# Size of the shared working-tile pool in a two-layer retention and stick-breaking trunk kernel

A Trainium2 kernel in Tile, reviewed for correctness before it was run.

## The reference

~~~python
import jax, jax.numpy as jnp
from jax import lax
import numpy as np
D_MODEL = 1024
BATCH = 1
SEQ = 512
DEPTH = 2
RET_HEADS = 4
RET_DK = 128
RET_DV = 256
RET_QK = RET_HEADS * RET_DK
RET_V = RET_HEADS * RET_DV
RET_CHUNK = 128
ROPE_BASE = 10000.0
SB_HEADS = 8
SB_DH = 64
SB_W = SB_HEADS * SB_DH
SB_BLOCK = 128
FF = ((8 * D_MODEL + 3 * 256 - 1) // (3 * 256)) * 256
NORM_EPS = 1e-6
IN_SPLITS = (RET_QK, RET_QK, RET_V, RET_V, SB_W, SB_W, SB_W, D_MODEL, D_MODEL)
IN_COLS = sum(IN_SPLITS)
kernel_name = "hybrid_retention_stickbreaking_gated"
def _rmsnorm(x, g):
    x32 = x.astype(jnp.float32)
    y = x32 * lax.rsqrt(jnp.mean(x32 * x32, axis=-1, keepdims=True) + NORM_EPS)
    return (y * g.astype(jnp.float32)).astype(x.dtype)
def _split_cols(p):
    offs = np.cumsum(IN_SPLITS)[:-1].tolist()
    return jnp.split(p, offs, axis=-1)
def _rope(x):
    S, d = x.shape[1], x.shape[-1]
    half = d // 2
    pos = jnp.arange(S, dtype=jnp.float32)
    inv = 1.0 / (ROPE_BASE ** (jnp.arange(half, dtype=jnp.float32) / half))
    ang = pos[:, None] * inv[None, :]
    cos = jnp.cos(ang)[None, :, None, :]
    sin = jnp.sin(ang)[None, :, None, :]
    x32 = x.astype(jnp.float32)
    x1, x2 = x32[..., :half], x32[..., half:]
    return jnp.concatenate([x1 * cos - x2 * sin, x1 * sin + x2 * cos], axis=-1)
def _retention_chunkwise(q, k, v):
    B, S, H, DK = q.shape
    DV = v.shape[-1]
    C = RET_CHUNK
    N = S // C
    log_g = jnp.log1p(-jnp.exp2(-5.0 - jnp.arange(H, dtype=jnp.float32)))
    q = q.reshape(B, N, C, H, DK)
    k = k.reshape(B, N, C, H, DK)
    v = v.reshape(B, N, C, H, DV)
    i = jnp.arange(C, dtype=jnp.float32)
    diff = i[:, None] - i[None, :]
    dec = jnp.where(diff[None] >= 0,
                    jnp.exp(log_g[:, None, None] * jnp.maximum(diff, 0.0)[None]), 0.0)
    scores = jnp.einsum('bnihd,bnjhd->bnhij', q, k) * dec[None, None]
    o_intra = jnp.einsum('bnhij,bnjhe->bnihe', scores, v)
    k_dec = jnp.exp(log_g[:, None] * (C - 1.0 - i)[None, :])
    kv = jnp.einsum('bnjhd,hj,bnjhe->nbhde', k, k_dec, v)
    chunk_dec = jnp.exp(log_g * C)[None, :, None, None]
    def step(R, kv_n):
        return chunk_dec * R + kv_n, R
    _, R_prev = lax.scan(step, jnp.zeros((B, H, DK, DV), jnp.float32), kv)
    q_dec = jnp.exp(log_g[:, None] * (i + 1.0)[None, :])
    o_cross = jnp.einsum('bnihd,nbhde,hi->bnihe', q, R_prev, q_dec)
    return (o_intra + o_cross).reshape(B, S, H, DV)
def _head_norm(y):
    mu = jnp.mean(y, axis=-1, keepdims=True)
    var = jnp.mean(jnp.square(y - mu), axis=-1, keepdims=True)
    return (y - mu) * lax.rsqrt(var + NORM_EPS)
def _stick_breaking(q, k, v):
    B, S, H, d = q.shape
    scale = d ** -0.5
    outs = []
    for blk in range(S // SB_BLOCK):
        start, end = blk * SB_BLOCK, (blk + 1) * SB_BLOCK
        qb = q[:, start:end]
        kk = k[:, :end]
        vv = v[:, :end]
        z = jnp.einsum('bqhd,bkhd->bhqk', qb, kk).astype(jnp.float32) * scale
        q_pos = start + jnp.arange(SB_BLOCK)
        k_pos = jnp.arange(end)
        mask = (k_pos[None, :] < q_pos[:, None])[None, None]
        log_beta = jax.nn.log_sigmoid(z)
        log_one_minus = jnp.where(mask, jax.nn.log_sigmoid(-z), 0.0)
        suffix = lax.cumsum(log_one_minus, axis=3, reverse=True) - log_one_minus
        A = jnp.where(mask, jnp.exp(log_beta + suffix), 0.0)
        outs.append(jnp.einsum('bhqk,bkhd->bqhd', A.astype(v.dtype), vv))
    return jnp.concatenate(outs, axis=1)
def _mixer(h, w_in, w_ret_o, w_sb_o, w_out):
    B, S, _ = h.shape
    proj = jnp.einsum('bsd,df->bsf', h, w_in)
    rq, rk, rv, rg, sq, sk, sv, gr, gs = _split_cols(proj)
    rq = _rope(rq.reshape(B, S, RET_HEADS, RET_DK))
    rk = _rope(rk.reshape(B, S, RET_HEADS, RET_DK)) * (RET_DK ** -0.5)
    rv = rv.reshape(B, S, RET_HEADS, RET_DV).astype(jnp.float32)
    ret = _head_norm(_retention_chunkwise(rq, rk, rv)).reshape(B, S, RET_V).astype(h.dtype)
    ret = ret * jax.nn.silu(rg)
    ret = jnp.einsum('bsv,vd->bsd', ret, w_ret_o)
    sb = _stick_breaking(sq.reshape(B, S, SB_HEADS, SB_DH),
                         sk.reshape(B, S, SB_HEADS, SB_DH),
                         sv.reshape(B, S, SB_HEADS, SB_DH)).reshape(B, S, SB_W)
    sb = jnp.einsum('bsv,vd->bsd', sb, w_sb_o)
    merged = jax.nn.sigmoid(gr) * ret + jax.nn.sigmoid(gs) * sb
    return jnp.einsum('bsd,de->bse', merged, w_out)
def _swiglu(h, w_gate_up, w_down):
    gu = jnp.einsum('bsd,df->bsf', h, w_gate_up)
    g, u = gu[..., :FF], gu[..., FF:]
    return jnp.einsum('bsf,fd->bsd', jax.nn.silu(g) * u, w_down)
def setup_inputs(seed: int = 0) -> dict:
    key = jax.random.key(seed)
    ks = jax.random.split(key, 10)
    f32 = jnp.float32
    def w(k, shape, fan_in):
        return jax.random.normal(k, shape, f32) * (fan_in ** -0.5)
    return {
        "x": jax.random.normal(ks[0], (BATCH, SEQ, D_MODEL), f32),
        "norm_mix": 1.0 + 0.02 * jax.random.normal(ks[1], (DEPTH, D_MODEL), f32),
        "w_in": w(ks[2], (DEPTH, D_MODEL, IN_COLS), D_MODEL),
        "w_ret_o": w(ks[3], (DEPTH, RET_V, D_MODEL), RET_V),
        "w_sb_o": w(ks[4], (DEPTH, SB_W, D_MODEL), SB_W),
        "w_out": w(ks[5], (DEPTH, D_MODEL, D_MODEL), D_MODEL),
        "norm_ffn": 1.0 + 0.02 * jax.random.normal(ks[6], (DEPTH, D_MODEL), f32),
        "w_gate_up": w(ks[7], (DEPTH, D_MODEL, 2 * FF), D_MODEL),
        "w_down": w(ks[8], (DEPTH, FF, D_MODEL), FF),
        "norm_final": 1.0 + 0.02 * jax.random.normal(ks[9], (D_MODEL,), f32),
    }
def reference(x, norm_mix, w_in, w_ret_o, w_sb_o, w_out, norm_ffn, w_gate_up, w_down, norm_final):
    h = x
    for layer in range(DEPTH):
        hn = _rmsnorm(h, norm_mix[layer])
        h = h + _mixer(hn, w_in[layer], w_ret_o[layer], w_sb_o[layer], w_out[layer])
        hn = _rmsnorm(h, norm_ffn[layer])
        h = h + _swiglu(hn, w_gate_up[layer], w_down[layer])
    return _rmsnorm(h, norm_final)
_drawn_inputs = setup_inputs
def setup_inputs(seed=0):
    import zlib
    import numpy as np
    out = dict(_drawn_inputs(seed))
    spreads = {}
    factors = {'norm_ffn': 2.759, 'norm_final': 2.853}
    for name, (base, spread) in spreads.items():
        noise = np.random.default_rng([zlib.crc32(name.encode()), seed]).standard_normal(out[name].shape)
        drawn = base * np.exp(spread * noise) if base else spread * noise
        out[name] = __import__('jax').numpy.asarray(drawn.astype(out[name].dtype))
    for name, factor in factors.items():
        out[name] = (out[name] * factor).astype(out[name].dtype)
    return out
~~~

## The kernel before

This version deadlocked:

~~~text
DeadlockException: Deadlock detected!
Tile a_2030 (needed by I-2031, InstMatmult from kernel.py::290) is waiting for a slot of tag 'a' (without tag= or offset=, a tile's tag is its name) of pool 'psa' (bufs=4); all of that tag's slots are held by a_1994, a_2003, a_2012, a_2021.
Tile at_l_2000 (needed by I-2002, InstTensorTensor from kernel.py::180) is waiting for a slot of tag 'slot' of pool 'slots' (bufs=37); all of that tag's slots are held by at_h_1999, dec_1953, dec_1954, dec_1955, dec_1956, qk_1143, qk_1146, qk_1282, qk_1285, qk_833, qk_836, qk_980, qk_983, rg_1992, rqk_h_1945, rqk_h_1949, rqk_l_1946, rqk_l_1950, rs_y_298, sb_h_1011, sb_h_1373, sb_h_1763, sb_l_1012, sb_l_1374, sb_l_1764, sv_h_697, sv_h_701, sv_h_705, sv_h_709, sv_l_698, sv_l_702, sv_l_706, sv_l_710, z_1687, z_1700, z_1772, z_1785.
Tile g_2453 (needed by I-2454, InstMatmult from kernel.py::59) is waiting for a slot of tag 'g' (without tag= or offset=, a tile's tag is its name) of pool 'psg' (bufs=4); all of that tag's slots are held by g_2084, g_2189, g_2283, g_2359.
Tile whi_2687 (needed by I-2688, InstActivation from kernel.py::47) is waiting for a slot of tag 'whi' (without tag= or offset=, a tile's tag is its name) of pool 'wp' (bufs=3); all of that tag's slots are held by whi_2449, whi_2525, whi_2619.
[cut]
~~~

~~~python
from contextlib import ExitStack
import numpy as np
import concourse.bass as bass
import concourse.tile as tile
from concourse import mybir
from concourse._compat import with_exitstack
F32 = mybir.dt.float32
F32R = mybir.dt.float32r
I32 = mybir.dt.int32
BF16 = mybir.dt.bfloat16
AF = mybir.ActivationFunctionType
ALU = mybir.AluOpType
P = 128
D = 1024
T = 512
L = 2
KC = D // P
NT = T // P
RH, DK, DV = 4, 128, 256
SH, SD = 8, 64
FF = 2816
NF = FF // P
EPS = 1e-6
NEG = -1e30
ORDER = "S0 A0 B0 C0 S1 T0 A1 V0+B1 C1 S2 T1 A2 V1+B2 C2 S3 T2 A3 V2+B3 C3 -0 T3 V3"
DOWN = [(0, 8), (8, 15), (15, 22)]
class Trunk:
    def __init__(self, ctx, tc):
        self.tc, self.nc = tc, tc.nc
        pool = lambda name, bufs, **k: ctx.enter_context(tc.tile_pool(name=name, bufs=bufs, **k))
        self.const = pool("const", 1)
        self.xgp = pool("xgp", 1)
        self.wp = pool("wp", 3)
        self.low = pool("low", 17)
        self.rawp = pool("rawp", 3)
        self.res = pool("res", 1)
        self.sm = pool("sm", 2)
        self.slots = pool("slots", 37)
        self.psg = pool("psg", 4, space=bass.MemoryType.PSUM)
        self.psa = pool("psa", 4, space=bass.MemoryType.PSUM)
    def unit(self, src, n=1024):
        nc = self.nc
        raw = self.rawp.tile([P, 1024], F32, name="raw", tag="raw")
        with self.tc.issue_after(self.last_load):
            nc.sync.dma_start(out=raw[:, :n], in_=src)
        hi = self.wp.tile([P, 1024], F32R, name="whi", tag="whi")
        nc.scalar.activation(hi[:, :n], raw[:, :n], AF.Copy)
        lo = self.wp.tile([P, 1024], F32R, name="wlo", tag="wlo")
        nc.vector.tensor_tensor(out=lo[:, :n], in0=raw[:, :n], in1=hi[:, :n], op=ALU.subtract)
        return hi, lo
    def slot(self, name, dt=F32, low=False):
        return (self.low if low else self.slots).tile([P, T], dt, name=name, tag="low" if low else "slot")
    def bank(self):
        return self.psg.tile([P, T], F32, name="g", tag="g")
    def abank(self):
        return self.psa.tile([P, T], F32, name="a", tag="a")
    def mm3(self, out, ah, al, bh, bl, start, stop):
        mm = self.nc.tensor.matmul
        mm(out, lhsT=ah, rhs=bh, start=start, stop=False)
        mm(out, lhsT=ah, rhs=bl, start=False, stop=False)
        mm(out, lhsT=al, rhs=bh, start=False, stop=stop)
    def feature_tile(self, src, xs, ps=None, first=True, last=True, off=0):
        n = len(xs)
        hi, lo = self.unit(src, n * P) if not isinstance(src, tuple) else src
        if ps is None:
            ps = self.bank()
        for c, (xh, xl) in enumerate(xs):
            s = slice(off + c * P, off + (c + 1) * P)
            self.mm3(ps, hi[:, s], lo[:, s], xh, xl, first and c == 0, last and c == n - 1)
        return ps
    def token_tiles(self, srcs, xs, beside):
        ps = [self.bank() for _ in range(NT)]
        for u, src in enumerate(srcs):
            hi, lo = self.unit(src)
            for t in range(NT):
                for c in range(2):
                    xh, xl = xs[2 * u + c]
                    ts, s = slice(t * P, (t + 1) * P), slice(c * T, (c + 1) * T)
                    first, last = u == 0 and c == 0, u == KC // 2 - 1 and c == 1
                    self.mm3_swapped(ps[t], xh[:, ts], xl[:, ts], hi[:, s], lo[:, s], first, last)
            if u < len(srcs) - 1:
                beside()
        return ps
    def mm3_swapped(self, out, ah, al, bh, bl, start, stop):
        mm = self.nc.tensor.matmul
        mm(out, lhsT=ah, rhs=bh, start=start, stop=False)
        mm(out, lhsT=al, rhs=bh, start=False, stop=False)
        mm(out, lhsT=ah, rhs=bl, start=False, stop=stop)
    def rsqrt(self, v, new, on_act=False):
        nc = self.nc
        a, y = new("rs_a"), new("rs_y")
        yi = y.bitcast(I32)
        nc.vector.tensor_single_scalar(out=yi, in_=v.bitcast(I32), scalar=1, op=ALU.logical_shift_right)
        nc.vector.tensor_scalar(out=yi, in0=yi, scalar1=-1, scalar2=0x5F3759DF, op0=ALU.mult, op1=ALU.add)
        for _ in range(3):
            if on_act:
                nc.scalar.activation(a, y, AF.Square)
            else:
                nc.vector.tensor_tensor(out=a, in0=y, in1=y, op=ALU.mult)
            nc.vector.scalar_tensor_tensor(out=a, in0=a, scalar=-0.5, in1=v, op0=ALU.mult, op1=ALU.mult)
            nc.vector.scalar_tensor_tensor(out=y, in0=a, scalar=1.5, in1=y, op0=ALU.add, op1=ALU.mult)
        return y
    def rms_rows(self, acc, width, on_act=True):
        ps = self.abank()
        for i, part in enumerate(self.split(acc, "acc")):
            self.nc.tensor.matmul(ps, lhsT=self.onesr, rhs=part, start=i == 0, stop=i == 1)
        v = self.slot("rs_v")
        self.nc.vector.tensor_scalar(out=v, in0=ps, scalar1=1.0 / width, scalar2=EPS, op0=ALU.mult, op1=ALU.add)
        return self.rsqrt(v, self.slot, on_act)
    def rms_tokens(self, accs, width, ts=range(NT)):
        n = len(ts)
        ps = self.bank()
        for j, t in enumerate(ts):
            for i, acc in enumerate(accs):
                self.nc.tensor.matmul(ps[:, j : j + 1], lhsT=acc[:, t * P : (t + 1) * P], rhs=self.ones[:, 0:1], start=i == 0, stop=i == len(accs) - 1)
        v = self.sm.tile([P, NT], F32, name="rs_v", tag="rs_v")[:, :n]
        self.nc.vector.tensor_scalar(out=v, in0=ps[:, :n], scalar1=1.0 / width, scalar2=EPS, op0=ALU.mult, op1=ALU.add)
        return self.rsqrt(v, lambda name: self.sm.tile([P, NT], F32, name=name, tag=name)[:, :n])
    def start_norm(self, which):
        self.norm_col = which
        self.acc = None
        self.xs = []
    def feed(self, c, square=True):
        nc, x, g = self.nc, self.x[c], self.norms[:, self.norm_col * KC + c : self.norm_col * KC + c + 1]
        xh = self.xgp.tile([P, T], F32R, name=f"xh{c}", tag=f"xh{c}")
        nc.scalar.activation(xh, x, AF.Copy, scale=g)
        xl = self.xgp.tile([P, T], F32R, name=f"xl{c}", tag=f"xl{c}")
        nc.vector.scalar_tensor_tensor(out=xl, in0=x, scalar=g, in1=xh, op0=ALU.mult, op1=ALU.subtract)
        self.xs.append((xh, xl))
        if square:
            self.square(c)
    def load_start(self, xT, norms, wf):
        nc = self.nc
        self.first = {}
        self.tc.keep_in_program_order(nc.scalar.preload_act_table_set("natural_log_exp_and_others"))
        def load(t, src):
            self.last_load = self.tc.keep_in_program_order(nc.sync.dma_start(out=t, in_=src)).ins
        def half(i, k):
            raw, hi, lo = self.slot("raw"), self.slot("whi", F32R), self.slot("wlo", F32R)
            load(raw, wf[8 + i][:, k * T : (k + 1) * T])
            nc.scalar.activation(hi, raw, AF.Copy)
            nc.vector.tensor_tensor(out=lo, in0=raw, in1=hi, op=ALU.subtract)
            self.first[i, k] = hi, lo
        self.start_norm(0)
        nc.scalar.dma_start(out=self.norms, in_=norms)
        for c in range(KC):
            load(self.x[c], xT[c * P : (c + 1) * P, :])
            self.feed(c, square=False)
            if c % 4 == 0:
                half(0, c // 4)
                half(1, c // 4)
            elif c % 4 == 1:
                half(2, c // 4)
                half(3, c // 4)
        for c in range(KC):
            self.square(c)
    def first_tiles(self):
        ps = [self.bank() for _ in range(4)]
        for c, (xh, xl) in enumerate(self.xs):
            for i in range(4):
                hi, lo = self.first[i, c // 4]
                s = slice(c % 4 * P, (c % 4 + 1) * P)
                self.mm3(ps[i], hi[:, s], lo[:, s], xh, xl, c == 0, c == KC - 1)
            if c == 4:
                rb = self.rms_rows(self.acc, D, on_act=False)
        return ps, rb
    def square(self, c):
        nc, x = self.nc, self.x[c]
        if self.acc is None:
            self.acc = self.sm.tile([P, T], F32, name="acc", tag="acc", bufs=1)
            nc.scalar.activation(self.acc, x, AF.Square)
        else:
            sq = self.sm.tile([P, T], F32, name="sq", tag="sq", bufs=2)
            nc.scalar.activation(sq, x, AF.Square)
            nc.gpsimd.tensor_tensor(out=self.acc, in0=self.acc, in1=sq, op=ALU.add)
    def split(self, src, name, low=False):
        nc = self.nc
        h, l = self.slot(name + "_h", F32R, low), self.slot(name + "_l", F32R, low)
        nc.scalar.activation(h, src, AF.Copy)
        nc.vector.tensor_tensor(out=l, in0=src, in1=h, op=ALU.subtract)
        return h, l
    def mixer(self, wf, wt, wsb, wro, wout, tabs, dec):
        nc, xs, slot = self.nc, self.xs, self.slot
        if self.first:
            first, rb = self.first_tiles()
        else:
            first = [self.feature_tile(wf[8], xs)]
            rb = self.rms_rows(self.acc, D)
        def scaled(u, name):
            ps = self.feature_tile(wf[u], xs)
            t = slot(name)
            nc.vector.tensor_tensor(out=t, in0=ps, in1=rb, op=ALU.mult)
            return t
        s_q, s_k = [], []
        for i in range(4):
            ps = first[i] if i < len(first) else self.feature_tile(wf[8 + i], xs)
            t = slot("sq")
            if self.first:
                nc.scalar.activation(t, ps, AF.Copy)
                ps = t
            nc.vector.scalar_tensor_tensor(out=t, in0=ps, scalar=SD**-0.5, in1=rb, op0=ALU.mult, op1=ALU.mult)
            s_q.append(t)
        self.first = None
        for i in range(4):
            s_k.append(scaled(12 + i, "sk"))
        s_v = []
        cosr, sinr = slot("cosr"), slot("sinr")
        for i, t in enumerate((cosr, sinr)):
            nc.scalar.dma_start(out=t, in_=tabs[i])
            nc.vector.tensor_tensor(out=t, in0=t, in1=rb, op=ALU.mult)
        qk = {}
        def rope(which, pr):
            u = which * 4 + pr * 2
            a = self.feature_tile(wf[u], xs)
            beside()
            b = self.feature_tile(wf[u + 1], xs)
            t = [slot("rt") for _ in range(4)]
            for ti, (s, tab) in zip(t, ((a, cosr), (b, sinr), (a, sinr), (b, cosr))):
                nc.vector.tensor_tensor(out=ti, in0=s, in1=tab, op=ALU.mult)
            for j in range(2):
                dst, s = slot("qk"), slice(64 * j, 64 * j + 64)
                nc.vector.tensor_tensor(out=dst[0:64, :], in0=t[0][s, :], in1=t[1][s, :], op=ALU.subtract)
                nc.vector.tensor_tensor(out=dst[64:128, :], in0=t[2][s, :], in1=t[3][s, :], op=ALU.add)
                qk[which, 2 * pr + j] = dst
            beside()
        vc = {}
        def values(half):
            ps = self.token_tiles([wt[half * 4 + i] for i in range(4)], xs, beside)
            for t in range(NT):
                v, (h, l) = slot("v"), (slot("vc_h", F32R, True), slot("vc_l", F32R, True))
                vc[t, half] = h, l
                for j in range(2):
                    c = slice(j * DV, (j + 1) * DV)
                    s = self.sm.tile([P, 1], F32, name="vs", tag="vs")
                    nc.scalar.activation(v[:, c], ps[t][:, c], AF.Copy, scale=ytok[:, t : t + 1], accum_out=s)
                    m = self.sm.tile([P, 1], F32, name="vm", tag="vm")
                    nc.vector.tensor_single_scalar(out=m, in_=s, scalar=-1.0 / DV, op=ALU.mult)
                    nc.scalar.activation(h[:, c], v[:, c], AF.Identity, bias=m)
                    nc.vector.scalar_tensor_tensor(out=l[:, c], in0=v[:, c], scalar=m, in1=h[:, c], op0=ALU.add, op1=ALU.subtract)
        sbx = []
        if self.norm_col:
            self.tc.keep_in_program_order(nc.scalar.preload_act_table_set("natural_log_exp_and_others"))
        ops = {}
        def stacked(pr):
            q, k = s_q[pr], s_k[pr]
            ops[pr] = []
            for j in range(2):
                m, o = slice(64 * j, 64 * j + 64), slice(64 - 64 * j, 128 - 64 * j)
                qq, kk, kl = slot("qq", F32R), slot("kk", F32R), slot("kl", F32R)
                nc.scalar.activation(kk[m, :], k[m, :], AF.Copy)
                nc.scalar.activation(qq[m, :], q[m, :], AF.Copy)
                nc.vector.tensor_tensor(out=qq[o, :], in0=q[m, :], in1=qq[m, :], op=ALU.subtract)
                nc.scalar.activation(kk[o, :], k[m, :], AF.Copy)
                for r in (m, o):
                    nc.vector.tensor_tensor(out=kl[r, :], in0=k[m, :], in1=kk[m, :], op=ALU.subtract)
                ops[pr].append((qq, kk, kl))
        at, cx = {}, {}
        def stick_weights(pr, kind):
            for j in range(2):
                parts = {"A": [(3, 0)], "B": [(2, 0)], "C": [(1, 0), (0, 256)]}[kind]
                n = T if kind == "A" else T - P
                zb = self.abank()
                z = zb[:, :n]
                qq, kk, kl = ops[pr][j]
                for i, o in parts:
                    w, qs = (i + 1) * P, slice(i * P, (i + 1) * P)
                    u = max(w, 2 * P)
                    nc.tensor.matmul(zb[:, o : o + u], lhsT=qq[:, qs], rhs=kk[:, :u], start=True, stop=False, skip_group_check=True)
                    nc.tensor.matmul(zb[:, o : o + u], lhsT=qq[:, qs], rhs=kl[:, :u], start=False, stop=False, skip_group_check=True)
                    nc.tensor.matmul(z[:, o + w - P : o + w], lhsT=self.identb, rhs=self.maskb, start=False, stop=True, skip_group_check=True)
                    cx[pr, j, i] = (kind, j, o)
                w, s = slot("w")[:, :n], slot("z")[:, :n]
                nc.scalar.activation(w, z, AF.Abs)
                nc.scalar.activation(w, w, AF.Exp, scale=-1.0)
                nc.scalar.activation(w, w, AF.Ln, bias=1.0)
                nc.vector.scalar_tensor_tensor(out=w, in0=z, scalar=0.0, in1=w, op0=ALU.max, op1=ALU.add)
                keep = self.keep[kind == "C"][:, :n]
                nc.vector.tensor_tensor_scan(out=s[:, ::-1], data0=keep[:, ::-1], data1=w[:, ::-1], initial=0.0, op0=ALU.mult, op1=ALU.subtract)
                nc.vector.tensor_tensor(out=s, in0=z, in1=s, op=ALU.add)
                self.last_exp = nc.scalar.activation(s, s, AF.Exp).ins
                at[pr, kind, j] = s
        place = {}
        def stick_turn(pr):
            groups = [("K0", [(0, 0, 0)]), ("K1", [(1, 0, 0)]), ("L0", [(0, 1, 0), (0, 3, 384)]), ("L1", [(1, 1, 0), (1, 3, 384)]), ("M", [(0, 2, 0), (1, 2, 256)])]
            for name, parts in groups:
                ps = self.abank()
                for j, kb, o in parts:
                    for i in range(kb, NT):
                        kind, _, zo = cx[pr, j, i]
                        nc.tensor.transpose(out=ps[:, o + (i - kb) * P : o + (i - kb + 1) * P], in_=at[pr, kind, j][:, zo + kb * P : zo + (kb + 1) * P], identity=self.ident)
                th, tl = self.split(ps, "at")
                for j, kb, o in parts:
                    place[pr, j, kb] = [t[:, o : o + (NT - kb) * P] for t in (th, tl)]
        def stick_values(pr):
            o, todo = self.abank(), []
            for kb in range(NT):
                for j in range(2):
                    h = 2 * pr + j
                    (vh, vl), (ah, al) = (t[:, h * SD : (h + 1) * SD] for t in s_v[kb]), place[pr, j, kb]
                    ops = ((vh, ah), (vh, al), (vl, ah))
                    for n, (v, a) in enumerate(ops):
                        todo.append((kb, n, j, o[64 * j : 64 * j + 64, kb * P :], v, a))
            for kb, n, j, out, v, a in sorted(todo, key=lambda x: x[:3]):
                nc.tensor.matmul(out, lhsT=v, rhs=a, start=kb == 0 and n == 0, stop=kb == NT - 1 and n == 2)
            sbx.append(self.split(o, "sb"))
        ro, sqs = {}, []
        parts, ret = {}, {}
        def retention_split(h):
            parts[h] = [self.split(qk[i, h], "rqk") for i in range(2)]
        def retention_weights(h):
            q, k = qk[0, h], qk[1, h]
            (qh, ql), (kh, kl) = parts[h]
            at = ret[h] = []
            for j in range(NT):
                n, o = T - j * P, 0 if j < NT - 1 else P
                ps, ks = self.abank()[:, :n], slice(j * P, (j + 1) * P)
                if o:
                    nc.tensor.matmul(ps, lhsT=k[:, ks], rhs=q[:, j * P :], start=True, stop=True)
                else:
                    self.mm3(ps, kh[:, ks], kl[:, ks], qh[:, j * P :], ql[:, j * P :], True, True)
                a, ah, al = slot("sc"), slot("sc_h", F32R), slot("sc_l", F32R)
                nc.vector.tensor_tensor(out=a[:, o : o + n], in0=ps, in1=self.dec[h][:, :n], op=ALU.mult)
                if o:
                    nc.gpsimd.memset(a[:, :o], 0.0)
                ah, al, a = (t[:, : o + n] for t in (ah, al, a))
                nc.scalar.activation(ah, a, AF.Copy)
                nc.vector.tensor_tensor(out=al, in0=a, in1=ah, op=ALU.subtract)
                at.append((T - o - n, ah, al))
        def retention_values(h):
            sq2 = []
            for e in range(2):
                ps = self.abank()
                for j, (o, ah, al) in enumerate(ret[h]):
                    c = slice((h % 2) * DV + e * P, (h % 2) * DV + (e + 1) * P)
                    vh, vl = vc[j, h // 2]
                    self.mm3(ps[:, o:], vh[:, c], vl[:, c], ah, al, j == 0, j == NT - 1)
                o, s = slot("ro"), slot("rsq")
                nc.scalar.activation(o, ps, AF.Copy)
                nc.scalar.activation(s, ps, AF.Square)
                ro[2 * h + e] = o
                sq2.append(s)
            nc.gpsimd.tensor_tensor(out=sq2[0], in0=sq2[0], in1=sq2[1], op=ALU.add)
            sqs.append(sq2[0])
        def pieces():
            for steps in ORDER.split():
                for step in steps.split("+"):
                    kind, pr = step[0], int(step[1])
                    if kind == "S":
                        stacked(pr)
                    elif kind == "T":
                        stick_turn(pr)
                    elif kind == "V":
                        stick_values(pr)
                    elif kind in "ABC":
                        stick_weights(pr, kind)
                yield
        ytok = self.sm.tile([P, NT], F32, name="ytok", tag="ytok")
        ps = self.abank()
        for t in range(NT):
            nc.tensor.transpose(out=ps[:, t * P : (t + 1) * P], in_=rb[:, t * P : (t + 1) * P], identity=self.ident)
        nc.vector.tensor_copy(ytok, ps[:, ::P])
        todo = pieces()
        beside = lambda: next(todo, None)
        ps = self.token_tiles([wt[8 + i] for i in range(4)], xs, beside)
        for t in range(NT):
            v, y = (slot("sv_h", F32R), slot("sv_l", F32R)), ytok[:, t : t + 1]
            nc.scalar.activation(v[0], ps[t], AF.Copy, scale=y)
            nc.vector.scalar_tensor_tensor(out=v[1], in0=ps[t], scalar=y, in1=v[0], op0=ALU.mult, op1=ALU.subtract)
            s_v.append(v)
        beside()
        for which in range(2):
            for pr in range(2):
                rope(which, pr)
        for half in range(2):
            values(half)
            beside()
        retention_split(0)
        self.dec = [slot("dec") for _ in range(RH)]
        for h in range(RH):
            nc.scalar.dma_start(out=self.dec[h], in_=dec[h])
        rg, rbh, retx = [], [], []
        def gate(j):
            s = slot("sig")
            with self.tc.issue_after(self.last_exp):
                nc.scalar.activation(s, rg[j], AF.Sigmoid)
            nc.vector.tensor_tensor(out=ro[j], in0=ro[j], in1=rg[j], op=ALU.mult)
            nc.vector.tensor_tensor(out=s, in0=s, in1=rbh[j // 2], op=ALU.mult)
            nc.vector.tensor_tensor(out=ro[j], in0=ro[j], in1=s, op=ALU.mult)
            retx.append(self.split(ro[j], "rt", True))
        for h in range(RH):
            rg.append(scaled(16 + 2 * h, "rg"))
            beside()
            retention_weights(h)
            if h:
                rbh.append(self.rms_rows(sqs[h - 1], DV))
            rg.append(scaled(17 + 2 * h, "rg"))
            beside()
            retention_values(h)
            if h < RH - 1:
                retention_split(h + 1)
        sbo = []
        def attention_out(i, us):
            t = scaled(32 + i, "gs")
            with self.tc.issue_after(self.last_exp):
                nc.scalar.activation(t, t, AF.Sigmoid)
            ps = self.feature_tile(us, sbx, off=(i % 2) * T)
            nc.vector.tensor_tensor(out=t, in0=ps, in1=t, op=ALU.mult)
            sbo.append(t)
        for i in range(8):
            if i % 2 == 0:
                us = self.unit(wsb[i // 2])
            attention_out(i, us)
            if i == 1:
                rbh.append(self.rms_rows(sqs[3], DV))
            gate(i)
        mx = []
        for i in range(8):
            g = scaled(24 + i, "gr")
            nc.scalar.activation(g, g, AF.Sigmoid)
            ps = self.feature_tile(wro[i], retx)
            nc.vector.tensor_tensor(out=g, in0=ps, in1=g, op=ALU.mult)
            nc.vector.tensor_tensor(out=g, in0=g, in1=sbo[i], op=ALU.add)
            mx.append(self.split(g, "mx"))
        for i in range(8):
            ps = self.feature_tile(wout[i], mx)
            nc.vector.tensor_tensor(out=self.x[i], in0=self.x[i], in1=ps, op=ALU.add)
            if i == 0:
                self.start_norm(self.norm_col + 1)
            self.feed(i)
    def ffn(self, wgu, wdn, last):
        nc, xs, slot = self.nc, self.xs, self.slot
        ax = []
        for f in range(NF):
            g = self.feature_tile(wgu[2 * f], xs)
            if f == 0:
                rb = self.rms_rows(self.acc, D)
            gs = slot("g")
            nc.vector.tensor_tensor(out=gs, in0=g, in1=rb, op=ALU.mult)
            nc.scalar.activation(gs, gs, AF.Silu)
            u = self.feature_tile(wgu[2 * f + 1], xs)
            us = slot("u")
            nc.vector.tensor_tensor(out=us, in0=u, in1=rb, op=ALU.mult)
            nc.vector.tensor_tensor(out=us, in0=us, in1=gs, op=ALU.mult)
            ax.append(self.split(us, "a", f < 8))
        for i in range(KC - 1 if last else KC):
            ps = self.bank()
            for a, b in DOWN:
                self.feature_tile(wdn[i][:, a * P : b * P], ax[a:b], ps, a == 0, b == NF)
            nc.vector.tensor_tensor(out=self.x[i], in0=self.x[i], in1=ps, op=ALU.add)
            if i == 0:
                self.start_norm(self.norm_col + 1)
            if last:
                self.square(i)
                self.final_turn(i)
            else:
                self.feed(i)
        return ax
    def final_turn(self, c, lo=0, hi=T):
        nc = self.nc
        if c == 0:
            self.xt = [[self.slot("xt") for _ in range(2)] for _ in range(NT)]
        if c % 4 == 0:
            self.turned = [self.abank() for _ in range(NT)]
        xg = self.slot("xg")
        nc.scalar.activation(xg[:, lo:hi], self.x[c][:, lo:hi], AF.Copy, scale=self.norms[:, 4 * KC + c : 4 * KC + c + 1])
        for t in range(lo // P, hi // P):
            ps = self.turned[t]
            nc.tensor.transpose(out=ps[:, c % 4 * P : (c % 4 + 1) * P], in_=xg[:, t * P : (t + 1) * P], identity=self.ident)
            if c == 3:
                nc.vector.tensor_copy(self.xt[t][0], ps)
    def finish(self, wdn, ax, out):
        nc, c = self.nc, KC - 1
        units = [self.unit(wdn[c][:, a * P : b * P], (b - a) * P) for a, b in DOWN]
        for lo in (0, T // 2):
            hi = lo + T // 2
            ps = self.bank()[:, : T // 2]
            for (a, b), u in zip(DOWN, units):
                self.feature_tile(u, [(h[:, lo:hi], l[:, lo:hi]) for h, l in ax[a:b]], ps, a == 0, b == NF)
            x = self.x[c][:, lo:hi]
            nc.vector.tensor_tensor(out=x, in0=x, in1=ps, op=ALU.add)
            sq = self.slot("sq7")
            nc.scalar.activation(sq[:, lo:hi], x, AF.Square)
            self.final_turn(c, lo, hi)
            ts = range(lo // P, hi // P)
            y = self.rms_tokens([self.acc, sq], D, ts)
            for j, t in enumerate(ts):
                xt, rows = self.xt[t], slice(t * P, (t + 1) * P)
                nc.vector.tensor_scalar(out=xt[0], in0=xt[0], scalar1=y[:, j : j + 1], scalar2=None, op0=ALU.mult)
                nc.scalar.activation(xt[1], self.turned[t], AF.Copy, scale=y[:, j : j + 1])
                nc.sync.dma_start(out=out[rows, 0:T], in_=xt[0])
                nc.scalar.dma_start(out=out[rows, T:D], in_=xt[1])
    def run(self, xT, norms, tabs, dec, sqr, wf, wt, wsb, wro, wout, wgu, wdn, out):
        nc = self.nc
        c = lambda shape, name, dt=F32: self.const.tile(shape, dt, name=name)
        self.norms = c([P, 5 * KC], "norms")
        self.x = [self.res.tile([P, T], F32, name=f"x{i}") for i in range(KC)]
        self.ident, mask, self.ones = (c([P, P], n) for n in ("ident", "mask", "ones"))
        self.load_start(xT, norms, wf[0])
        for i, t in enumerate((self.ident, mask, self.ones)):
            with self.tc.issue_after(self.last_load):
                nc.sync.dma_start(out=t, in_=sqr[i])
        self.identb, self.maskb = (c([P, P], n, BF16) for n in ("identb", "maskb"))
        self.onesr = c([P, P], "onesr", F32R)
        nc.vector.tensor_copy(self.onesr, self.ones)
        nc.gpsimd.tensor_copy(self.identb, self.ident)
        nc.gpsimd.tensor_copy(self.maskb, mask)
        self.keep = []
        for i in range(2):
            t = c([P, T], f"keep{i}", BF16)
            nc.gpsimd.memset(t, 1.0)
            if i:
                nc.gpsimd.memset(t[:, 2 * P - 1 : 2 * P], 0.0)
            self.keep.append(t)
        for l in range(L):
            self.mixer(wf[l], wt[l], wsb[l], wro[l], wout[l], tabs, dec)
            ax = self.ffn(wgu[l], wdn[l], l == L - 1)
        self.finish(wdn[L - 1], ax, out)
@with_exitstack
def trunk(ctx, tc, *args):
    Trunk(ctx, tc).run(*args)
def _constants():
    half = DK // 2
    inv = np.float32(1.0) / (10000.0 ** (np.arange(half) / half)).astype(np.float32)
    ang = (inv[:, None] * np.arange(T, dtype=np.float32)[None, :]).astype(np.float64)
    tabs = np.stack([np.tile(f(ang), (2, 1)) for f in (np.cos, np.sin)])
    log_g = np.log1p(-np.exp2(-5.0 - np.arange(RH)))
    diff = np.arange(T)[None, :] - np.arange(P)[:, None]
    dec = np.exp(log_g[:, None, None] * np.maximum(diff, 0)[None]) * (diff >= 0)[None] * DK**-0.5
    i = np.arange(P)
    sqr = np.stack([np.eye(P), np.where(i[None, :] < i[:, None], 0.0, NEG), np.ones((P, P))])
    return {k: np.ascontiguousarray(v.astype(np.float32)) for k, v in dict(tabs=tabs, dec=dec, sqr=sqr).items()}
def _columns(w, cols):
    k = w.shape[1] // P
    t = w[:, :, cols].reshape(L, k, P, -1, P)
    return np.ascontiguousarray(t.transpose(0, 3, 2, 1, 4)).reshape(L, -1, P, k * P)
def _rows(w, lo, n):
    t = w[:, :, lo : lo + n].reshape(L, KC // 2, 2, P, n // T, T)
    return np.ascontiguousarray(t.transpose(0, 4, 1, 3, 2, 5)).reshape(L, -1, P, 2 * T)
def kernel(**inputs):
    import concourse.bacc as bacc
    from concourse.bass_utils import run_bass_kernel_spmd
    a = {k: np.asarray(v) for k, v in inputs.items()}
    w_in, wgu = a["w_in"], a["w_gate_up"]
    rope = []
    for base in (0, RH * DK):
        for pr in range(2):
            for half in range(2):
                for h in (2 * pr, 2 * pr + 1):
                    rope += list(range(base + h * DK + half * 64, base + h * DK + half * 64 + 64))
    r = lambda lo, n: list(range(lo, lo + n))
    feat = rope + r(3072, 512) + r(3584, 512) + r(2048, 1024) + r(4608, 1024) + r(5632, 1024)
    gu = [c for f in range(NF) for base in (0, FF) for c in r(base + f * P, P)]
    norms = np.stack([a["norm_mix"][0], a["norm_ffn"][0], a["norm_mix"][1], a["norm_ffn"][1], a["norm_final"]])
    arrays = {
        "xT": np.ascontiguousarray(a["x"][0].T),
        "norms": np.ascontiguousarray(norms.reshape(5, KC, P).transpose(2, 0, 1)).reshape(P, 5 * KC),
        **_constants(),
        "wf": _columns(w_in, feat),
        "wt": np.concatenate([_rows(w_in, 1024, 1024), _rows(w_in, 4096, 512)], 1),
        "wsb": np.ascontiguousarray(_columns(a["w_sb_o"], r(0, D)).reshape(L, 4, 2, P, T).transpose(0, 1, 3, 2, 4)).reshape(L, 4, P, 2 * T),
        "wro": _columns(a["w_ret_o"], r(0, D)),
        "wout": _columns(a["w_out"], r(0, D)),
        "wgu": _columns(wgu, gu),
        "wdn": _columns(a["w_down"], r(0, D)),
    }
    nc = bacc.Bacc("TRN2", target_bir_lowering=False, num_devices=1)
    args = [nc.dram_tensor(f"in_{k}", v.shape, F32, kind="ExternalInput").ap() for k, v in arrays.items()]
    args.append(nc.dram_tensor("out", (T, D), F32, kind="ExternalOutput").ap())
    with tile.TileContext(nc) as tc:
        trunk(tc, *args)
    res = run_bass_kernel_spmd(nc, [{f"in_{k}": v for k, v in arrays.items()}], core_ids=[0])
    return res.results[0]["out"][None]
~~~

## The change

The build of the previous version stopped in a deadlock: the 512-column working tiles shared by attention, retention and the gates had used up all 37 slots of the `slots` pool. This version gives the pool 39 slots, which uses most of the SBUF still free. The schedule, the arithmetic and the other pools stay as they were. The two extra slots are meant to let the last stick-breaking transposes be copied out, so that their PSUM banks are released and the schedule continues.

~~~diff
--- before.py
+++ after.py
@@ -34,9 +34,9 @@
         self.low = pool("low", 17)
         self.rawp = pool("rawp", 3)
         self.res = pool("res", 1)
         self.sm = pool("sm", 2)
-        self.slots = pool("slots", 37)
+        self.slots = pool("slots", 39)
         self.psg = pool("psg", 4, space=bass.MemoryType.PSUM)
         self.psa = pool("psa", 4, space=bass.MemoryType.PSUM)
     def unit(self, src, n=1024):
         nc = self.nc
~~~

## The check

The check is the build for the chip, then a run in the instruction-level simulator with its race detector on. The run must end, and the outputs must be finite and agree with the reference within bounds. The ways it can end:

A. it passes
B. a data race: two accesses to the same memory (SBUF, PSUM or DRAM) that nothing orders, a PSUM bank conflict among them
C. a semaphore race: a wait that different increments can meet, or an increment or clear that is not ordered with a wait and can change what the wait sees
D. deadlock or hang: instructions wait on each other for ever, whether the build finds the cycle, the simulator stops, or the run times out
E. NaN or inf turns up in an output or on the way
F. wrong values: finite, but they differ from the reference by more than the check allows
G. a read of memory that was never written or still holds another tile's data, or an access out of bounds
H. the build refuses the kernel: no space, an operand or instruction that the hardware rules do not allow, or a check of the builder such as low-precision accumulation
I. the chip stops the program with an error

## The review, before the run

Only `self.slots = pool("slots", 39)` changes. Dataflow, layouts, numerics and semaphores are as before. Two questions decide the outcome: does the pool still fit in SBUF, and are two more slots enough?

**Space, bytes per partition**
- `const` is about 4768, `xgp` 32768, `wp` 24576 and `low` 34816.
- `rawp` is 12288, `res` 16384, and `sm` about 6528 with small tiles padded to 32 bytes.
- `slots` is now 39 × 2048 = 79872.
- The sum is about 212000. The Trainium skill's SBUF page gives about 208 KiB (212992) usable on trn2. It fits with under 1 KiB to spare; coarser padding could tip it over.

**PSUM**
`psg` 4 plus `psa` 4 fill the eight banks, unchanged.

**Slots at the old stop**
The old build stopped in `stick_turn(3)`, reached from the first `beside()` of the `for h in range(RH)` loop. The held list splits as follows:
- Long-lived: 4 `dec`, 8 `qk`, 4 `rqk`, 1 `rg`, 1 `rs_y` (`rb`), 6 `sb`, 8 `sv`. That is 32.
- Four `z` tiles (A and B of pair 3), last read by the transposes of group M.
- One `at_h`, from group K0.

**Can any of the 32 leave early?**
- `sv` waits for V3, which the code places after `retention_weights(0)`.
- `sb` and `rg` wait for `attention_out` and `gate`.
- `dec` is read only by instructions that write `sc`, a later tile of the same tag.
- Six `qk` wait for later `retention_split` calls. The two of head 0 wait for the fp32 matmul at j=3.
- `rqk` is free only after the `mm3` calls for j=0, 1 and 2, the last of which needs the third retention bank.
- `rb` is read by every later `scaled`.

**Replay with 39**
Tiles of one tag take slots in code order, so the sequence is forced.
1. K0 `at_l` takes slot 38. K0's bank is released, M gets it, its transposes run, and the four `z` are freed.
2. K1 `at_h` takes a slot. In use: 32 + 3 = 35.
3. K1 `at_l` takes a slot. K1's bank goes to retention j=0.
4. L0 `at_h` and `at_l` take slots. L0's bank goes to retention j=1.
5. L1 `at_h` takes the 39th slot: 32 + 7 = 39.
6. L1 `at_l` has no slot.

At that point the four `psa` banks belong to L1, M, retention j=0 and retention j=1. L1 needs `at_l`. M needs two `at` tiles that come after it. The two retention banks need `sc` tiles, which come later still. The j=2 bank, whose matmuls would free the four `rqk`, cannot be had. V3's output bank comes after all of these.

Nothing in the cycle can move, so the pool is one slot short here. In full, T3 wants 32 + 10 = 42 slots, and only three can be saved this way. `psg` then fills behind it, because later `rg` tiles also need slots.

`low` has 17 slots for the 16 `vc` tiles and does not help, because `self.split(ps, "at")` uses the default `slots` pool.

**Checked and sound**
- More slots cannot hurt the stages before T3, which already got through with 37.
- The unwritten head of `sc` at j=3 is covered by `nc.gpsimd.memset(a[:, :o], 0.0)`.
- Accumulation flags, dtypes and the rsqrt steps are untouched.
- Tile generates the ordering between engines, so a race is unlikely.

**Least trust:** the ten `at` tiles of T3, held together with `dec`, `qk`, `rqk`, `sv` and `sb`, while V3 sits behind `retention_weights(0)`.

Chances: A 5%, B 1%, C 0.5%, D 85%, E 0.5%, F 1.5%, G 0.5%, H 5.5%, I 0.5%.

Forecast: D

## The result

The version deadlocked.

~~~text
DeadlockException: Deadlock detected!
Tile at_l_2027 (needed by I-2029, InstTensorTensor from kernel.py::180) is waiting for a slot of tag 'slot' of pool 'slots' (bufs=39); all of that tag's slots are held by at_h_1999, at_h_2008, at_h_2017, at_h_2026, at_l_2000, at_l_2009, at_l_2018, dec_1953, dec_1954, dec_1955, dec_1956, qk_1143, qk_1146, qk_1282, qk_1285, qk_833, qk_836, qk_980, qk_983, rg_1992, rqk_h_1945, rqk_h_1949, rqk_l_1946, rqk_l_1950, rs_y_298, sb_h_1011, sb_h_1373, sb_h_1763, sb_l_1012, sb_l_1374, sb_l_1764, sv_h_697, sv_h_701, sv_h_705, sv_h_709, sv_l_698, sv_l_702, sv_l_706, sv_l_710.
Tile a_2059 (needed by I-2060, InstMatmult from kernel.py::59) is waiting for a slot of tag 'a' (without tag= or offset=, a tile's tag is its name) of pool 'psa' (bufs=4); all of that tag's slots are held by a_2021, a_2030, a_2039, a_2049.
Tile g_2453 (needed by I-2454, InstMatmult from kernel.py::59) is waiting for a slot of tag 'g' (without tag= or offset=, a tile's tag is its name) of pool 'psg' (bufs=4); all of that tag's slots are held by g_2084, g_2189, g_2283, g_2359.
Tile whi_2687 (needed by I-2688, InstActivation from kernel.py::47) is waiting for a slot of tag 'whi' (without tag= or offset=, a tile's tag is its name) of pool 'wp' (bufs=3); all of that tag's slots are held by whi_2449, whi_2525, whi_2619.
Tile raw_2827 (needed by I-2828, InstDMACopy from kernel.py::45) is waiting for a slot of tag 'raw' (without tag= or offset=, a tile's tag is its name) of pool 'rawp' (bufs=3); all of that tag's slots are held by raw_2685, raw_2691, raw_2748.
If the tiles on a line above must be live at the same time, raise bufs= for their tag or give some of them another tag.
  line 569, in kernel: with tile.TileContext(nc) as tc:
~~~

## The repair

A later version passed the same check. Against the failing version:

~~~diff
--- before.py
+++ after.py
@@ -22,16 +22,15 @@
 NF = FF // P
 EPS = 1e-6
 NEG = -1e30
-ORDER = "S0 A0 B0 C0 S1 T0 A1 V0+B1 C1 S2 T1 A2 V1+B2 C2 S3 T2 A3 V2+B3 C3 -0 T3 V3"
+ORDER = "S0 A0 B0 C0 S1 T0 U0+A1 V0+B1 C1 S2 T1 U1+A2 V1+B2 C2 S3 T2 U2+A3 V2+B3 C3 -0 T3 U3 V3"
 DOWN = [(0, 8), (8, 15), (15, 22)]
 class Trunk:
     def __init__(self, ctx, tc):
         self.tc, self.nc = tc, tc.nc
         pool = lambda name, bufs, **k: ctx.enter_context(tc.tile_pool(name=name, bufs=bufs, **k))
         self.const = pool("const", 1)
-        self.xgp = pool("xgp", 1)
         self.wp = pool("wp", 3)
-        self.low = pool("low", 17)
+        self.low = pool("low", 33)
         self.rawp = pool("rawp", 3)
         self.res = pool("res", 1)
         self.sm = pool("sm", 2)
@@ -122,9 +121,9 @@
         self.xs = []
     def feed(self, c, square=True):
         nc, x, g = self.nc, self.x[c], self.norms[:, self.norm_col * KC + c : self.norm_col * KC + c + 1]
-        xh = self.xgp.tile([P, T], F32R, name=f"xh{c}", tag=f"xh{c}")
+        xh = self.slot("xh", F32R, True)
         nc.scalar.activation(xh, x, AF.Copy, scale=g)
-        xl = self.xgp.tile([P, T], F32R, name=f"xl{c}", tag=f"xl{c}")
+        xl = self.slot("xl", F32R, True)
         nc.vector.scalar_tensor_tensor(out=xl, in0=x, scalar=g, in1=xh, op0=ALU.mult, op1=ALU.subtract)
         self.xs.append((xh, xl))
         if square:
@@ -266,42 +265,40 @@
                     w, qs = (i + 1) * P, slice(i * P, (i + 1) * P)
                     u = max(w, 2 * P)
                     nc.tensor.matmul(zb[:, o : o + u], lhsT=qq[:, qs], rhs=kk[:, :u], start=True, stop=False, skip_group_check=True)
-                    nc.tensor.matmul(zb[:, o : o + u], lhsT=qq[:, qs], rhs=kl[:, :u], start=False, stop=False, skip_group_check=True)
-                    nc.tensor.matmul(z[:, o + w - P : o + w], lhsT=self.identb, rhs=self.maskb, start=False, stop=True, skip_group_check=True)
+                    nc.tensor.matmul(zb[:, o : o + u], lhsT=qq[:, qs], rhs=kl[:, :u], start=False, stop=True, skip_group_check=True)
                     cx[pr, j, i] = (kind, j, o)
                 w, s = slot("w")[:, :n], slot("z")[:, :n]
                 nc.scalar.activation(w, z, AF.Abs)
                 nc.scalar.activation(w, w, AF.Exp, scale=-1.0)
                 nc.scalar.activation(w, w, AF.Ln, bias=1.0)
                 nc.vector.scalar_tensor_tensor(out=w, in0=z, scalar=0.0, in1=w, op0=ALU.max, op1=ALU.add)
-                keep = self.keep[kind == "C"][:, :n]
-                nc.vector.tensor_tensor_scan(out=s[:, ::-1], data0=keep[:, ::-1], data1=w[:, ::-1], initial=0.0, op0=ALU.mult, op1=ALU.subtract)
+                for i, o in parts:
+                    e = o + (i + 1) * P
+                    keep = self.keep[:, T - (i + 1) * P :]
+                    nc.vector.tensor_tensor_scan(out=s[:, o:e][:, ::-1], data0=keep[:, ::-1], data1=w[:, o:e][:, ::-1], initial=NEG, op0=ALU.mult, op1=ALU.subtract)
                 nc.vector.tensor_tensor(out=s, in0=z, in1=s, op=ALU.add)
                 self.last_exp = nc.scalar.activation(s, s, AF.Exp).ins
                 at[pr, kind, j] = s
         place = {}
-        def stick_turn(pr):
-            groups = [("K0", [(0, 0, 0)]), ("K1", [(1, 0, 0)]), ("L0", [(0, 1, 0), (0, 3, 384)]), ("L1", [(1, 1, 0), (1, 3, 384)]), ("M", [(0, 2, 0), (1, 2, 256)])]
-            for name, parts in groups:
-                ps = self.abank()
+        def stick_turn(pr, second):
+            groups = [("M", [(0, 2, 0), (1, 2, 256)]), ("L0", [(0, 1, 0), (0, 3, 384)]), ("L1", [(1, 1, 0), (1, 3, 384)]), ("K0", [(0, 0, 0)]), ("K1", [(1, 0, 0)])]
+            for name, parts in groups[3:] if second else groups[:3]:
+                ps, t = self.abank(), slot("at")
                 for j, kb, o in parts:
                     for i in range(kb, NT):
                         kind, _, zo = cx[pr, j, i]
                         nc.tensor.transpose(out=ps[:, o + (i - kb) * P : o + (i - kb + 1) * P], in_=at[pr, kind, j][:, zo + kb * P : zo + (kb + 1) * P], identity=self.ident)
-                th, tl = self.split(ps, "at")
-                for j, kb, o in parts:
-                    place[pr, j, kb] = [t[:, o : o + (NT - kb) * P] for t in (th, tl)]
+                    place[pr, j, kb] = t[:, o : o + (NT - kb) * P]
+                if name[0] == "K":
+                    nc.vector.tensor_copy(t, ps)
+                else:
+                    nc.scalar.activation(t, ps, AF.Copy)
         def stick_values(pr):
-            o, todo = self.abank(), []
+            o = self.abank()
             for kb in range(NT):
                 for j in range(2):
                     h = 2 * pr + j
-                    (vh, vl), (ah, al) = (t[:, h * SD : (h + 1) * SD] for t in s_v[kb]), place[pr, j, kb]
-                    ops = ((vh, ah), (vh, al), (vl, ah))
-                    for n, (v, a) in enumerate(ops):
-                        todo.append((kb, n, j, o[64 * j : 64 * j + 64, kb * P :], v, a))
-            for kb, n, j, out, v, a in sorted(todo, key=lambda x: x[:3]):
-                nc.tensor.matmul(out, lhsT=v, rhs=a, start=kb == 0 and n == 0, stop=kb == NT - 1 and n == 2)
+                    nc.tensor.matmul(o[64 * j : 64 * j + 64, kb * P :], lhsT=s_v[kb][:, h * SD : (h + 1) * SD], rhs=place[pr, j, kb], start=kb == 0, stop=kb == NT - 1)
             sbx.append(self.split(o, "sb"))
         ro, sqs = {}, []
         parts, ret = {}, {}
@@ -347,8 +344,8 @@
                     kind, pr = step[0], int(step[1])
                     if kind == "S":
                         stacked(pr)
-                    elif kind == "T":
-                        stick_turn(pr)
+                    elif kind in "TU":
+                        stick_turn(pr, kind == "U")
                     elif kind == "V":
                         stick_values(pr)
                     elif kind in "ABC":
@@ -363,9 +360,8 @@
         beside = lambda: next(todo, None)
         ps = self.token_tiles([wt[8 + i] for i in range(4)], xs, beside)
         for t in range(NT):
-            v, y = (slot("sv_h", F32R), slot("sv_l", F32R)), ytok[:, t : t + 1]
-            nc.scalar.activation(v[0], ps[t], AF.Copy, scale=y)
-            nc.vector.scalar_tensor_tensor(out=v[1], in0=ps[t], scalar=y, in1=v[0], op0=ALU.mult, op1=ALU.subtract)
+            v = slot("sv")
+            nc.scalar.activation(v, ps[t], AF.Copy, scale=ytok[:, t : t + 1])
             s_v.append(v)
         beside()
         for which in range(2):
@@ -413,14 +409,16 @@
             if i == 1:
                 rbh.append(self.rms_rows(sqs[3], DV))
             gate(i)
-        mx = []
+        gr, mx = [], []
         for i in range(8):
-            g = scaled(24 + i, "gr")
-            nc.scalar.activation(g, g, AF.Sigmoid)
+            gr.append(scaled(24 + i, "gr"))
+            nc.scalar.activation(gr[i], gr[i], AF.Sigmoid)
+        for i in range(8):
+            g = gr[i]
             ps = self.feature_tile(wro[i], retx)
             nc.vector.tensor_tensor(out=g, in0=ps, in1=g, op=ALU.mult)
             nc.vector.tensor_tensor(out=g, in0=g, in1=sbo[i], op=ALU.add)
-            mx.append(self.split(g, "mx"))
+            mx.append(self.split(g, "mx", True))
         for i in range(8):
             ps = self.feature_tile(wout[i], mx)
             nc.vector.tensor_tensor(out=self.x[i], in0=self.x[i], in1=ps, op=ALU.add)
@@ -494,23 +492,16 @@
         c = lambda shape, name, dt=F32: self.const.tile(shape, dt, name=name)
         self.norms = c([P, 5 * KC], "norms")
         self.x = [self.res.tile([P, T], F32, name=f"x{i}") for i in range(KC)]
-        self.ident, mask, self.ones = (c([P, P], n) for n in ("ident", "mask", "ones"))
+        self.ident, self.ones = (c([P, P], n) for n in ("ident", "ones"))
         self.load_start(xT, norms, wf[0])
-        for i, t in enumerate((self.ident, mask, self.ones)):
+        for i, t in enumerate((self.ident, self.ones)):
             with self.tc.issue_after(self.last_load):
                 nc.sync.dma_start(out=t, in_=sqr[i])
-        self.identb, self.maskb = (c([P, P], n, BF16) for n in ("identb", "maskb"))
         self.onesr = c([P, P], "onesr", F32R)
         nc.vector.tensor_copy(self.onesr, self.ones)
-        nc.gpsimd.tensor_copy(self.identb, self.ident)
-        nc.gpsimd.tensor_copy(self.maskb, mask)
-        self.keep = []
-        for i in range(2):
-            t = c([P, T], f"keep{i}", BF16)
-            nc.gpsimd.memset(t, 1.0)
-            if i:
-                nc.gpsimd.memset(t[:, 2 * P - 1 : 2 * P], 0.0)
-            self.keep.append(t)
+        self.keep = c([P, T], "keep", BF16)
+        nc.gpsimd.memset(self.keep, 1.0)
+        nc.gpsimd.affine_select(out=self.keep, in_=self.keep, pattern=[[-1, T]], base=T - P - 1, channel_multiplier=1, compare_op=ALU.not_equal, fill=0.0)
         for l in range(L):
             self.mixer(wf[l], wt[l], wsb[l], wro[l], wout[l], tabs, dec)
             ax = self.ffn(wgu[l], wdn[l], l == L - 1)
@@ -526,8 +517,7 @@
     log_g = np.log1p(-np.exp2(-5.0 - np.arange(RH)))
     diff = np.arange(T)[None, :] - np.arange(P)[:, None]
     dec = np.exp(log_g[:, None, None] * np.maximum(diff, 0)[None]) * (diff >= 0)[None] * DK**-0.5
-    i = np.arange(P)
-    sqr = np.stack([np.eye(P), np.where(i[None, :] < i[:, None], 0.0, NEG), np.ones((P, P))])
+    sqr = np.stack([np.eye(P), np.ones((P, P))])
     return {k: np.ascontiguousarray(v.astype(np.float32)) for k, v in dict(tabs=tabs, dec=dec, sqr=sqr).items()}
 def _columns(w, cols):
     k = w.shape[1] // P
~~~

## Which parts matter

Each of these was run through the same check:

- only the part of the repair at lines 125 to 270 (from `xh = self.xgp.tile([P, T], F32R, name=f"xh{c}", tag=f"xh{c}")`) of the failing version: deadlocked ("DeadlockException: Deadlock detected! / Tile whi_1825 (needed by I-1826, InstActivation from kernel.py::47) is waiting for a slot of tag 'whi' (without tag= or offset=, a tile's tag is its name) of pool 'wp' (bufs=3); all of that tag's slots are held by whi_1630, whi_1684, whi_1767. / Tile raw_2151 (needed by I-2152, InstDMACopy from kernel.py::45) is waiting for a slot of tag 'raw' (without tag= or offset=, a tile's tag is its name) of pool 'rawp' (bufs=3); all of that tag's slots are held by raw_1823, raw_1929, raw_2046.")
- only the part of the repair at lines 366 to 419 (from `v, y = (slot("sv_h", F32R), slot("sv_l", F32R)), ytok[:, t : t + 1]`) of the failing version: was refused by the build ("IndexError: too many indices for AP: access pattern is 1-dimensional, but 2 were indexed /   line 363, in <lambda>: beside = lambda: next(todo, None) /   line 353, in pieces: stick_values(pr)")
- the repair without its part at lines 277 to 295 (from `keep = self.keep[kind == "C"][:, :n]`) of the failing version: was refused by the build ("IndexError: too many indices for AP: access pattern is 1-dimensional, but 2 were indexed /   line 81, in token_tiles: beside() /   line 356, in <lambda>: beside = lambda: next(todo, None)")

## Why

**The fault.** The pool `self.slots = pool("slots", 39)` is too small for what is live when `stick_turn(3)` runs. `T3` is entry 21 of `ORDER`. The `beside()` calls before the head loop number 4 + 8 + 8 = 20, so `T3` falls in the first `beside()` of `h = 0`, and `V3` falls after `retention_weights(0)`.

**Who is who.** Every group of `stick_turn` makes one bank, four transposes, two `at` tiles, one copy and one subtract, nine numbers in all. Counting in nines from `a_1994`:
- K0 is `a_1994`, K1 is `a_2003`, L0 is `a_2012`, L1 is `a_2021` and M is `a_2030`.
- Retention follows with j=0 at `a_2039`, j=1 at `a_2049` and j=2 at `a_2059`.
- The waiter `at_l_2027`, needed by I-2029, is therefore the low half of group L1.

**The count.** The message lists 4 `dec`, 8 `qk`, 4 `rqk`, 1 `rg`, 1 `rs_y`, 6 `sb` and 8 `sv`, which is 32. It also lists seven `at` tiles. The sum is 39.

**The cycle, in code order.**
1. All 39 holders come before `at_l_2027` in the code. Each is released only by work that comes after it.
2. The nearest release is that of the four `rqk` tiles. Their last reader is the `mm3` of retention j=2, which needs bank `a_2059`.
3. That bank waits for one of `a_2021`, `a_2030`, `a_2039` and `a_2049`. The first is L1's own bank, which is free only after I-2029 has written `at_l_2027`.
4. M's `at` tiles and the `sc` tiles of j=0 and j=1 follow `at_l_2027` in the `slot` tag, so those banks cannot be emptied either.

The other holders wait further on. `sv` and the `at` tiles wait for `V3`, `sb` for `attention_out`, and `dec` for instructions that write `sc`.

The lines on `g`, `whi` and `raw` are consequences. `scaled` empties a `g` bank into a later `slot` tile, and the weight loads back up behind it.

**What the repair does.** It keeps 39 slots and lowers the demand.
- `v = slot("sv")` stores one tile per token block instead of a high and low pair: 4 instead of 8.
- `ps, t = self.abank(), slot("at")` stores one `at` tile per group: 5 instead of 10.
- Counted over the same long-lived set plus all `at` tiles, that is 28 + 5 = 33 instead of 32 + 10 = 42. It is not a live count of the repaired order: `U3` and `V3` run after `retention_weights(0)`, and the six `z` tiles of pair 3 are held until the transposes of `U3`.
- The new `stick_values` multiplies these F32 tiles directly, which is what allows the single copies.
- `U` splits the five groups over two pieces and puts K0 and K1 last.

This is a cure, because fewer `sv` and `at` tiles have to be live together.

**What is not part of it.** Removing `maskb` and `identb` and changing the `keep` scan do not change the number of `slot` tiles. Dropping `xgp` (16 tiles) while `low` goes from 17 to 33 moves equal space. Hoisting the `gr` loop and placing `mx` in `low` act after `T3`.

**What the partial runs decide.** Lines 125 to 270 alone still deadlock, with `whi` and `raw` as the printed waiters. In that run `low` is still 17 while `xh`/`xl` and the `vc` tiles both use it. The printed lines do not name `low`.

Lines 366 to 419 alone are refused, because the old `stick_values` still unpacks `s_v[kb]` as a pair. The repair without lines 277 to 295 is refused too. By the code, `self.keep[kind == "C"][:, :n]` then indexes a single tile. These two refusals show only that the lines depend on one another.

**Not settled.** No run isolates `sv`, `at` or `U`, so which of them suffices is not run. Whether 40 slots would schedule or fit is not run. Whether the `low`, `gr` and `mx` changes are needed for a later stage is not run.

## On a chip

The build raises the exception at `with tile.TileContext(nc) as tc:`, so no program reaches a chip. The cycle is real rather than a checker's caution: the Trainium skill's page on debugging hangs names an unsatisfiable set of dependencies or semaphore waits as a cause of kernel hangs, and waits built from this cycle would be one.

## The review in hindsight

The review was right, and its replay matches the tool message tile for tile. The deciding step was to follow the forced slot order through T3, ending in "L1 `at_h` takes the 39th slot: 32 + 7 = 39" and "L1 `at_l` has no slot". It paired that with the four banks "L1, M, retention j=0 and retention j=1" and with the j=2 bank that would have freed `rqk`. All of these appear in the message.

One sentence is wrong: "In full, T3 wants 32 + 10 = 42 slots, and only three can be saved this way." That would make 39 enough and contradicts its own replay. The replay saves only two, M's pair, which may come after the `rqk` tiles are freed, and it needs a 40th slot for L1's `at_l`. The line "one slot short here" is the consistent one.

## What to carry to other kernels

When a pool is enlarged to break a deadlock, do not stop at the waiter that the old message named. Replay the tag's tiles in code order with the new count, and for each holder write down the instruction that frees it and the bank or slot that instruction needs. In this kernel two more slots only moved the stop from `at_l_2000` to `at_l_2027`. The version that passed kept the pool size and halved the `sv` and `at` tiles live together, along with other changes.
